# A change to a kernel

A Trainium2 kernel in raw Bass. Each change is traced through the code before it is run; then its result is given, and at the end why.

## The inputs

From the reference program:

~~~python
D_MODEL = 1024
BATCH = 1
SEQ = 256
DEPTH = 2
N_HEADS = 8
HEAD_DIM = 64
V_HEAD_DIM = 2 * HEAD_DIM
ATTN_QK_W = N_HEADS * 2 * HEAD_DIM
ATTN_V_W = N_HEADS * V_HEAD_DIM
Q_BLOCK = 128
CONV_W = 1024
CONV_K = 3
NUM_BUCKETS = 32
MAX_DISTANCE = 128
FF_DENSE = 2816
N_EXPERTS = 8
TOP_K = 2
FF_EXPERT = 3584
RMS_EPS = 1e-6
IN_W = 2 * ATTN_QK_W + ATTN_V_W + 3 * CONV_W + 2 * D_MODEL
N_DENSE_LAYERS = (DEPTH + 1) // 2
N_MOE_LAYERS = DEPTH // 2
kernel_name = "hybrid_diffattn_shortconv_moe_trunk"
_drawn_inputs = setup_inputs
def setup_inputs(seed: int = 0) -> dict:
    key = jax.random.key(seed)
    ks = jax.random.split(key, 17)
    f32 = jnp.float32
    nrm = lambda k, shape, s: (jax.random.normal(k, shape, f32) * s)
    x = jax.random.normal(ks[0], (BATCH, SEQ, D_MODEL), f32)
    rel_bias = nrm(ks[1], (NUM_BUCKETS, N_HEADS), 0.5)
    mix_norm_g = 1.0 + nrm(ks[2], (DEPTH, D_MODEL), 0.02)
    w_in = nrm(ks[3], (DEPTH, D_MODEL, IN_W), D_MODEL ** -0.5)
    lam_qk = nrm(ks[4], (DEPTH, 4, HEAD_DIM), 0.1)
    subln_g = 1.0 + nrm(ks[5], (DEPTH, V_HEAD_DIM), 0.02)
    conv_w = nrm(ks[6], (DEPTH, CONV_K, CONV_W), CONV_K ** -0.5)
    w_o_attn = nrm(ks[7], (DEPTH, ATTN_V_W, D_MODEL), ATTN_V_W ** -0.5)
    w_o_conv = nrm(ks[8], (DEPTH, CONV_W, D_MODEL), CONV_W ** -0.5)
    w_o = nrm(ks[9], (DEPTH, D_MODEL, D_MODEL), D_MODEL ** -0.5)
    ffn_norm_g = 1.0 + nrm(ks[10], (DEPTH, D_MODEL), 0.02)
    dense_w_gate_up = nrm(ks[11], (N_DENSE_LAYERS, D_MODEL, 2 * FF_DENSE), D_MODEL ** -0.5)
    dense_w_down = nrm(ks[12], (N_DENSE_LAYERS, FF_DENSE, D_MODEL), FF_DENSE ** -0.5)
    router_w = nrm(ks[13], (N_MOE_LAYERS, D_MODEL, N_EXPERTS), D_MODEL ** -0.5)
    expert_w_gate_up = nrm(ks[14], (N_MOE_LAYERS, N_EXPERTS, D_MODEL, 2 * FF_EXPERT), D_MODEL ** -0.5)
    expert_w_down = nrm(ks[15], (N_MOE_LAYERS, N_EXPERTS, FF_EXPERT, D_MODEL), FF_EXPERT ** -0.5)
    final_norm_g = 1.0 + nrm(ks[16], (D_MODEL,), 0.02)
    return {"x": x, "rel_bias": rel_bias, "mix_norm_g": mix_norm_g, "w_in": w_in,
            "lam_qk": lam_qk, "subln_g": subln_g, "conv_w": conv_w,
            "w_o_attn": w_o_attn, "w_o_conv": w_o_conv, "w_o": w_o,
            "ffn_norm_g": ffn_norm_g, "dense_w_gate_up": dense_w_gate_up,
            "dense_w_down": dense_w_down, "router_w": router_w,
            "expert_w_gate_up": expert_w_gate_up, "expert_w_down": expert_w_down,
            "final_norm_g": final_norm_g}
def setup_inputs(seed=0):
    import zlib
    import numpy as np
    out = dict(_drawn_inputs(seed))
    spreads = {}
    factors = {}
    for name, (base, spread) in spreads.items():
        noise = np.random.default_rng([zlib.crc32(name.encode()), seed]).standard_normal(out[name].shape)
        drawn = base * np.exp(spread * noise) if base else spread * noise
        out[name] = __import__('jax').numpy.asarray(drawn.astype(out[name].dtype))
    for name, factor in factors.items():
        out[name] = (out[name] * factor).astype(out[name].dtype)
    return out
~~~

## The kernel

This version passes the check below. Parts that the changes do not touch are left out, as marked.

~~~python
import math
from contextlib import ExitStack
import concourse.bass as bass
from concourse import mybir
P = 128
F32 = mybir.dt.float32
F32R = mybir.dt.float32r
I32 = mybir.dt.int32
ALU = mybir.AluOpType
ACT = mybir.ActivationFunctionType
AX = mybir.AxisListType.X
D = 1024
SEQ = 256
TT = SEQ // P
KC = D // P
# ... lines 16 to 21 left out
FE = 3584
EXPERTS = 8
CHUNK = 512
HALF = 2048
RAW = 6
# ... lines 27 to 29 left out
MSTEPS = FE // CHUNK
# ... lines 31 to 33 left out
NARROW = P // 2
LINE = 384
BIG = 1e30
MIX_HALVES = 44
DENSE_HALVES = 3 * FSTEPS
BLOCK_HALVES = 6 * MSTEPS
CYCLES = BLOCK_HALVES // RAW
MIX0 = (0, MIX_HALVES + DENSE_HALVES)
DENSE0 = MIX_HALVES
MOE0 = 2 * MIX_HALVES + DENSE_HALVES
# ... lines 44 to 73 left out
    uses, last, at, before_it = {b: 0 for b in (4, 5, 6, 7)}, {}, {}, {}
# ... lines 75 to 85 left out
NORM_AT = {0: 0, 1: MIX_HALVES, 2: MIX0[1], 3: MOE0}
# ... lines 87 to 90 left out
def build(nc, x, rel_bias, mix_norm_g, lam_qk, subln_g, conv_w, ffn_norm_g, router_w, final_norm_g,
          mix_slabs, dense_slabs, expert_slabs, bucket_of, out):
    lines = nc.dram_tensor("bias_lines", (HEADS, P, LINE), F32, kind="Internal").ap()
    with ExitStack() as ctx:
# ... lines 95 to 106 left out
        cT_lo = sb("cT_lo", [P, KC * SEQ], F32R)
# ... lines 108 to 127 left out
        before = sb("before", [P, P])
        ones = sb("ones", [P, P])
        iota_1 = sb("iota_1", [P, P])
        zero_r = sb("zero_r", [P, CHUNK], F32R)
# ... lines 132 to 151 left out
        earlier = sb("earlier", [P, EXPERTS, EXPERTS])
# ... lines 153 to 156 left out
        first = sb("first", [P, TT, EXPERTS])
# ... lines 158 to 176 left out
        bank = [ctx.enter_context(nc.psum_tensor(f"bank{b}", [P, CHUNK], F32)) for b in range(8)]
# ... lines 178 to 197 left out
        ffT_hi, ffT_lo = cT_hi[:, 0:CHUNK], cT_lo[:, 0:CHUNK]
        y_hi, y_lo = cT_hi[:, CHUNK:CHUNK + D], cT_lo[:, CHUNK:CHUNK + D]
        pick_r = cT_hi[:, 1536:1792].rearrange("p (t j) -> p t j", t=TT)
        spread_r = cT_hi[:, 1792:2048].rearrange("p (t j) -> p t j", t=TT)
# ... lines 202 to 208 stand in the diff
        silu_T, prod_T = rows[:, 0:SEQ], rows[:, SEQ:2 * SEQ]
        upper, iota_x, fold = wgt[:, 0:P], wgt[:, P:2 * P], wgt[:, 2 * P:2 * P + NARROW]
        col_no = squares[:, :, :].rearrange("p t e -> p (t e)")[:, 0:COLS * 2 * EXPERTS].rearrange(
# ... lines 212 to 218 left out
        landed = [sem(f"landed{i}") for i in range(RAW)]
        early_in = {MOE0 + i: sem(f"early_in{i}") for i in (3, 4)}
        hi_ready, lo_ready, half_used = sem("hi_ready"), sem("lo_ready"), sem("half_used")
# ... lines 222 to 249 left out
        e_silu, e_rows, e_turn, e_hi, e_lo = sem("e_silu"), sem("e_rows"), sem("e_turn"), sem("e_hi"), sem("e_lo")
# ... lines 251 to 255 left out
        col_ready, iota_ready, fold_ready = sem("col_ready"), sem("iota_ready"), sem("fold_ready")
# ... lines 257 to 271 left out
        def load_half(sp, n, src, cyc=0, slot_free=False):
            if n >= RAW and not slot_free:
                sp.wait_ge(lo_ready, n - RAW + 1 + RAW * cyc)
            sp.dma_start(w_raw[:, n % RAW, :], src).then_inc(landed[n % RAW], 16)
# ... lines 276 to 293 left out
        def split_hi(act, n, cyc=0):
# ... lines 295 to 305 left out
        def split_lo(eng, n, cyc=0):
            early = is_opening(n, cyc) and n in early_raw
            eng.wait_ge(hi_ready, n + 1 + RAW * cyc)
            if n >= MOE0 and n % RAW == 4:
                eng.tensor_tensor(in_pair(lo_slot(n)), in_pair(raw_of(n, early)), hi_slot(n),
                                  ALU.subtract).then_inc(lo_ready, 1)
            else:
                eng.tensor_tensor(lo_slot(n), raw_of(n, early), hi_slot(n), ALU.subtract).then_inc(lo_ready, 1)
        def product(pe, dst, hi, lo, whi, wlo, first, last):
            pe.matmul(dst, hi, whi, start=first, stop=False, skip_group_check=True)
            pe.matmul(dst, hi, wlo, start=False, stop=False, skip_group_check=True)
            return pe.matmul(dst, lo, whi, start=False, stop=last, skip_group_check=True)
        def half_parts(n, rows_, c):
            hi, lo = hi_slot(n), lo_slot(n)
# ... lines 320 to 366 left out
        def _(sp):
# ... lines 368 to 397 left out
            load_half(sp, n + DENSE_HALVES - 1, dense_slabs[DENSE_HALVES - 1])
            for s in range(MIX_HALVES):
                load_half(sp, MIX0[1] + s, mixer_source(1, s))
            def stream_expert(e, b, opening=False):
                def gate_up(i, m):
                    return one(expert_slabs, BLOCK_HALVES * e + 6 * m + i)
                def down_rows(i, m):
# ... lines 405 to 413 stand in the diff
                    job_in_bank(sp, 1, ("values", HEADS - 1), 7)
                    load_early(sp, MOE0 + 3, gate_up(3, 0))
                    sp.wait_ge(biased, DEPTH * HEADS)
# ... lines 417 to 438 stand in the diff
            with sp.Fori(1, last + 1) as b:
                e = sp.value_load(ctl_i[0:1, bass.ds(b + 1, 1)], min_val=0, max_val=EXPERTS - 1)
# ... lines 441 to 446 left out
        def _(pool):
# ... lines 448 to 465 left out
            def norm_split(q):
                pool.wait_ge(lo_ready, NORM_AT[q] + 1)
                split_lo(pool, NORM_AT[q] + 1)
# ... lines 469 to 474 left out
            def head_norm(head):
# ... lines 476 to 487 left out
                for t in range(TT):
                    pool.wait_ge(scaled, 2 * head + t + 1)
# ... lines 490 to 498 stand in the diff
                norm_split(2 * layer + 1)
            job_in_bank(pool, DEPTH - 1, ("turn_w", HEADS - 1), 6)
            chain(pool.memset(upper[:, 0:NARROW], 0.0))
            pool.memset(upper[:, NARROW:P], 1.0).then_inc(const_ready, 1)
            for c in range(COLS):
                chain(pool.memset(col_no[:, c, :], float(c)))
            for t in range(TT):
                pool.wait_ge(hr_hi_ready, t + 1)
                pool.tensor_tensor(hr_lo[:, t, :], hrow[:, t, :], hr_hi[:, t, :], ALU.subtract).then_inc(hr_lo_ready, 1)
# ... lines 508 to 570 left out
        def _(act):
            def bias_lines():
                for h in range(HEADS):
                    act.wait_ge(line_ps, h + 1)
                    act.activation(bias[:, h, :], bank[4 + h % 4][:, 0:LINE], ACT.Copy).then_inc(line_sb, 1)
                    if h == 0:
                        act.wait_ge(conv_ps, 1)
                        act.activation(convT[:, :, :, :].rearrange("p l w c -> p (l w c)"),
                                       bank[4][:, LINE:LINE + DEPTH * 3 * KC], ACT.Copy).then_inc(conv_sb, 1)
# ... lines 580 to 585 left out
            def norm_sums(q, t):
                if q == 0:
                    act.wait_ge(x_in[t], 16)
                elif t == 0:
                    act.wait_ge(hrow_ready, 2 * q)
                if q:
                    act.wait_ge(x_new, X_ADDS[q] - 2 * (TT - 1 - t))
                if q or t:
                    act.wait_ge(ss_ready, 2 * q + t)
                act.activation(part[:, :], X[:, t, :], ACT.Square,
                               accum_out=ssq[:, t:t + 1]).then_inc(ss_ready, 1)
            def norm_hi(q, t):
                for g in range(2):
                    act.wait_ge(norm_ps, 4 * q + 2 * t + g + 1)
# ... lines 600 to 611 stand in the diff
                    norm_sums(q, 1)
                norm_hi(q, 1)
# ... lines 614 to 617 left out
            def mixer(layer):
                n0 = MIX0[layer]
                for s in range(MIX_HALVES + 1):
                    if s < MIX_HALVES - 1:
                        split_hi(act, n0 + s + 2)
                    if s == 38 and layer == 1:
                        act.wait_ge(rtr_in, 16)
                        act.activation(rtr_parts[:, :, 0, :], rtr[:, :].rearrange("p (k e) -> p k e", e=EXPERTS),
                                       ACT.Copy).then_inc(rtr_hi_ready, 1)
# ... lines 627 to 642 left out
                    for u in range(UNITS):
# ... lines 644 to 649 left out
                        if kind != "cc":
                            act.wait_ge(half_used, n0 + s)
# ... lines 652 to 723 left out
            def dense():
                def silu(m):
                    for t in range(TT):
                        act.wait_ge(d_rows, 2 * m + 1)
                        act.activation(tok_c(part)[:, t, 0:FFW], bank[t][:, 0:FFW], ACT.Silu).then_inc(d_silu, 1)
                def turn_hi(m):
                    act.wait_ge(d_turn, m + 1)
                    act.activation(ffT_hi, bank[2][:, :], ACT.Copy).then_inc(d_hi, 1)
                n0 = DENSE0
                split_hi(act, n0 + 2)
                act.wait_ge(half_used, n0 + 2)
                silu(0)
                split_hi(act, n0 + 3)
                with act.Fori(0, (FSTEPS - 1) // 2) as it:
                    for i in range(2):
# ... lines 739 to 744 left out
                        act.wait_ge(half_used, n + 2 + RAW * it)
                        silu(m)
                turn_hi(FSTEPS - 1)
            def experts():
                act.wait_ge(hrow_ready, 8)
                for t in range(TT):
                    act.activation(hr_hi[:, t, :], hrow[:, t, :], ACT.Copy).then_inc(hr_hi_ready, 1)
# ... lines 752 to 755 left out
                act.activation(places[:, :, :].rearrange("p a e -> p (a e)"), bank[5][:, 0:3 * EXPERTS],
                               ACT.Copy).then_inc(places_out, 1)
                split_hi(act, MOE0 + 3)
                def gathered(g, i, two=False):
                    act.wait_ge(gather_ps, 4 * g + i + 1)
                    b, lo = (6, 0) if i == 0 else (3, NARROW)
                    if two:
                        act.activation(xg_two[:, 0:4, lo:lo + NARROW], bank_quads(b)[:, :, lo:lo + NARROW],
                                       ACT.Copy).then_inc(xg_act, 1)
                    else:
                        act.activation((xg_hi if i == 0 else xg_lo)[:, 0:CHUNK], bank[b][:, :],
                                       ACT.Copy).then_inc(xg_act, 1)
                def take_y(b):
                    act.wait_ge(half_used, MOE0 + BLOCK_HALVES * b)
                    act.wait_ge(spread_ready, 2 * b)
# ... lines 771 to 785 stand in the diff
                    act.activation(up_raw, bank[1][:, :], ACT.Copy).then_inc(e_rows, 1)
# ... lines 787 to 878 stand in the diff
                for i in (4, 5):
                    split_hi(act, MOE0 + i)
                wide_block(0, opening=True, next_narrow=True)
                act.wait_ge(route_ready, 1)
                last = act.value_load(ctl_i[0:1, 0:1], min_val=EXPERTS - 1, max_val=EXPERTS - 1 + SLOTS)
                with act.Fori(0, 2) as i:
# ... lines 885 to 905 left out
            act.wait_ge(e_rows, MSTEPS * EXPERTS)
# ... lines 907 to 911 left out
        def _(dve):
# ... lines 913 to 933 left out
            def add_sums(q, t):
                if t == 0:
                    dve.wait_ge(sum_ps, q)
                else:
                    dve.wait_ge(half_used, NORM_AT[q])
                for hf in range(2):
                    b = 4 + 2 * t + hf if q == 2 else 2 * hf + t
                    cols = slice(CHUNK * hf, CHUNK * (hf + 1))
                    dve.tensor_tensor(X[:, t, cols], X[:, t, cols], bank[b][:, :], ALU.add).then_inc(x_new, 1)
            def norm_lo(q, t):
                for g in range(2):
                    dve.wait_ge(hT_hi_ready, 4 * q + 2 * t + g + 1)
                    dve.tensor_tensor(k_tok(hT_lo)[:, 4 * g:4 * g + 4, P * t:P * t + P],
                                      bank_quads(NORM_BANK[q] + 2 * t + g),
# ... lines 948 to 953 stand in the diff
                if q:
                    add_sums(q, 1)
                    norm_lo(q, 0)
                norm_rows(q, 1)
                if q == 0:
                    split_lo(dve, 0)
                    norm_lo(q, 0)
                norm_lo(q, 1)
                dve.wait_ge(lo_ready, NORM_AT[q] + 2)
            def mixer(layer):
                n0 = MIX0[layer]
                for s in range(MIX_HALVES + 1):
# ... lines 966 to 983 left out
                    if s == 38 and layer == 1:
                        dve.wait_ge(rtr_hi_ready, 1)
                        dve.tensor_tensor(rtr_parts[:, :, 1, :], rtr[:, :].rearrange("p (k e) -> p k e", e=EXPERTS),
                                          rtr_parts[:, :, 0, :], ALU.subtract).then_inc(rtr_lo_ready, 1)
                    for u in range(UNITS):
# ... lines 989 to 994 left out
                        cols = slice(CHUNK * i, CHUNK * (i + 1))
# ... lines 996 to 1074 left out
                def gated(m):
                    for t in range(TT):
                        dve.wait_ge(d_silu, 2 * m + t + 1)
                        if t == 0:
                            dve.wait_ge(d_lo, m + 1)
                        dve.tensor_tensor(tok_c(rows)[:, t, 0:FFW], bank[t][:, FFW:2 * FFW], tok_c(part)[:, t, 0:FFW],
                                          ALU.mult).then_inc(d_rows, 1)
                def turn_lo(m):
                    dve.wait_ge(d_hi, m + 1)
                    dve.tensor_tensor(ffT_lo, bank[2][:, :], ffT_hi, ALU.subtract).then_inc(d_lo, 1)
# ... lines 1085 to 1098 left out
            def route():
# ... lines 1100 to 1149 left out
                dve.tensor_tensor(fold[:, :], ident[:, 0:NARROW], ident[:, NARROW:P], ALU.add).then_inc(fold_ready, 1)
            def experts():
# ... lines 1152 to 1168 left out
                def gathered(g, i, two=False):
                    dve.wait_ge(gather_ps, 4 * g + i + 1)
                    b, lo = (7, 0) if i == 1 else (6, NARROW)
                    if two:
                        dve.tensor_copy(xg_two[:, 4:KC, lo:lo + NARROW],
                                        bank_quads(b)[:, :, lo:lo + NARROW]).then_inc(xg_dve, 1)
                    else:
                        dve.tensor_copy((xg_hi if i == 1 else xg_lo)[:, CHUNK:D], bank[b][:, :]).then_inc(xg_dve, 1)
                def take_y(b):
                    for hf in range(2):
                        dve.wait_ge(y_hi_ready, 2 * b + hf + 1)
                        dve.scalar_tensor_tensor(out=y_lo[:, CHUNK * hf:CHUNK * (hf + 1)], in0=bank[4 + hf][:, :],
                                                 scalar=gate[:, 0:1], in1=y_hi[:, CHUNK * hf:CHUNK * (hf + 1)],
                                                 op0=ALU.mult, op1=ALU.subtract).then_inc(y_lo_ready, 1)
                def add_scattered(b, i):
                    t, hf = i // 2, i % 2
# ... lines 1185 to 1206 stand in the diff
                def next_pick(b):
                    dve.wait_ge(route_ready, 1)
                    dve.wait_ge(spread_ps, b + 1)
                    make_pick(b + 1)
# ... lines 1211 to 1289 stand in the diff
                for i in (4, 5):
                    split_lo(dve, MOE0 + i)
                wide_block(0, opening=True, next_narrow=True)
                dve.wait_ge(route_ready, 1)
                last = dve.value_load(ctl_i[0:1, 0:1], min_val=EXPERTS - 1, max_val=EXPERTS - 1 + SLOTS)
                with dve.Fori(0, 2) as i:
# ... lines 1296 to 1341 left out
        def _(pe):
# ... lines 1343 to 1362 left out
            def mixer(layer):
                n0 = MIX0[layer]
                def half(s, tiles, chunks=range(4)):
                    u, hf = unit_of(s)
                    hi, lo = {"conv": (k_tok(cT_hi), k_tok(cT_lo)),
                              "attn": (k_tok(aT_hi), k_tok(aT_lo))}.get(UNIT[u][0], (k_tok(hT_hi), k_tok(hT_lo)))
                    pe.wait_ge(lo_ready, n0 + s + 1)
                    for t in tiles:
                        for c in chunks:
                            k = 4 * hf + c
                            whi, wlo = half_parts(n0 + s, 4, c)
# ... lines 1374 to 1461 left out
            def dense():
# ... lines 1463 to 1482 left out
                def gate_up(n, cyc):
                    for hf in range(2):
                        pe.wait_ge(lo_ready, n + hf + 1 + RAW * cyc)
                        for t in range(TT):
                            ins = tile_half(n, hf, t)
                        ins.then_inc(half_used, 1)
# ... lines 1489 to 1495 left out
                def down(n, cyc, m, closing=False):
                    pe.wait_ge(lo_ready, n + 1 + RAW * cyc)
                    pe.wait_ge(d_lo, m + 2)
                    for t in range(TT):
                        for j in range(2):
                            whi, wlo = half_parts(n, 2, j)
                            at = slice(SEQ * j + P * t, SEQ * j + P * t + P)
                            for hf in range(2):
                                cols = slice(CHUNK * hf, CHUNK * (hf + 1))
# ... lines 1505 to 1520 left out
            def experts():
                pe.wait_ge(rtr_lo_ready, 1)
                hi, lo = k_tok(hT_hi), k_tok(hT_lo)
                for t in range(TT):
                    norm_turn(3, t)
                    pe.wait_ge(hT_lo_ready, 12 + 2 * (t + 1))
                    for k in range(KC):
                        at = slice(P * t, P * t + P)
# ... lines 1529 to 1552 left out
                def up_half(n, cyc, b, hf, two=False):
                    pe.wait_ge(lo_ready, n + hf + 1 + RAW * cyc)
                    for c in range(4):
                        k = 4 * hf + c
                        whi, wlo = half_parts(n + hf, 4, c)
                        at = slice(P * k, P * k + P)
                        if two:
                            ins = both_parts(bank[b][:, :], xg_two[:, k, :], whi, wlo, k == 0, k == KC - 1)
                        else:
                            ins = product(pe, bank[b][:, :], xg_hi[:, at], xg_lo[:, at], whi, wlo, k == 0, k == KC - 1)
                    ins.then_inc(half_used, 1)
                def up(n, cyc, b, two=False):
                    for hf in range(2):
                        up_half(n, cyc, b, hf, two)
                def both_parts(dst, x, whi, wlo, first, last):
                    pe.matmul(dst, x, whi, start=first, stop=False, skip_group_check=True)
# ... lines 1569 to 1587 stand in the diff
                        for j in range(2):
                            whi, wlo = half_parts(n + i, 2, j)
# ... lines 1590 to 1601 stand in the diff
                    bk = (6, 7, 3, 6)[i]
                    if i == 3:
                        pe.wait_ge(x_add, 4 * b + 1)
                    cols = slice(CHUNK * hf, CHUNK * (hf + 1))
                    pe.matmul(bank[bk][:, :], spread_r[:, t, :], y_hi[:, cols], start=True, stop=False)
                    pe.matmul(bank[bk][:, :], spread_r[:, t, :], y_lo[:, cols], start=False,
# ... lines 1608 to 1620 left out
                def block(b, two=False, opening=False, closing=False):
                    c = CYCLES * b
                    turned = fold_turn if two else turn
                    pe.wait_ge(xg_act, 2 * b + 2)
                    pe.wait_ge(xg_dve, 2 * b + 2)
                    if closing:
                        pe.wait_ge(xg_both, 1)
# ... lines 1628 to 1636 stand in the diff
                        pe.wait_ge(y_lo_ready, 2 * b)
                        for i in range(3):
                            scatter(b, i)
                    up(MOE0 + 6, c, 1, two)
# ... lines 1641 to 1665 stand in the diff
                block(5, two=True)
                with pe.Fori(6, last) as b:
                    block(b)
                block(last, two=True, closing=True)
# ... lines 1670 to 1696 left out
    both = np.concatenate([w[:, c0:c0 + n], w[:, ff + c0:ff + c0 + n]], axis=1)
# ... lines 1698 to 1700 left out
def weight_slabs(w_in, w_o_attn, w_o_conv, w_o, dense_w_gate_up, dense_w_down, expert_w_gate_up, expert_w_down):
    import numpy as np
    mix = np.empty((DEPTH, MIX_HALVES, P, HALF), np.float32)
    for layer in range(DEPTH):
# ... lines 1705 to 1717 left out
    for e in range(EXPERTS):
        for m in range(MSTEPS):
            at = BLOCK_HALVES * e + 6 * m
# ... lines 1721 to 1744 left out
~~~

## The check

Each version is built for the chip and then run in the instruction-level simulator with its race detector on. The run must end, and the outputs must be finite and agree with the reference within bounds. A version can fail by a data race, a semaphore race, a deadlock, NaN or inf, wrong values, a read of memory that it has not written, or a refusal by the build. The simulator fills memory that was never written with NaN and refuses most reads of bytes that still belong to an earlier tile.

## Change 1, to the kernel above

~~~diff
--- before.py
+++ after.py
@@ -202,7 +202,8 @@
         pick = prob[:, 0, 0:256].rearrange("p (t j) -> p t j", t=TT)
         xg_hi, xg_lo = hT_hi[:, 0:D], hT_lo[:, 0:D]
         hr_hi, hr_lo = tok_d(aT_hi), tok_d(aT_lo)
-        ffT_two = ffT_hi.rearrange("p (j s) -> p j s", s=P)
+        ff_hi, ff_lo = (ffT_hi, zero_r[:, :]), (ffT_lo, cT_lo[:, CHUNK + D:2 * CHUNK + D])
+        ff_two = [hi.rearrange("p (j s) -> p j s", s=P) for hi in ff_hi]
         xg_two = xg_hi.rearrange("p (k s) -> p k s", s=P)
         xg_lo_k = xg_lo.rearrange("p (k s) -> p k s", s=P)
         gate_raw, up_raw = part[:, 0:CHUNK], part[:, CHUNK:2 * CHUNK]
@@ -405,9 +406,9 @@
                     return one(expert_slabs, BLOCK_HALVES * e + 6 * m + 4 + i)
                 def load_step(m, cyc):
                     for i in range(4):
-                        load_half(sp, MOE0 + 4 + i, gate_up(i, m), cyc)
+                        load_half(sp, MOE0 + 8 + i, gate_up(i, m), cyc)
                     for i in range(2):
-                        load_half(sp, MOE0 + 8 + i, down_rows(i, m - 1), cyc)
+                        load_half(sp, MOE0 + 12 + i, down_rows(i, m - 2), cyc)
                 for i in range(3):
                     load_half(sp, MOE0 + i, gate_up(i, 0), CYCLES * b)
                 if opening:
@@ -417,22 +418,21 @@
                     load_early(sp, MOE0 + 4, gate_up(0, 1))
                     for i in range(1, 4):
                         load_half(sp, MOE0 + 4 + i, gate_up(i, 1))
-                    load_half(sp, MOE0 + 8, down_rows(0, 0))
-                    load_half(sp, MOE0 + 9, down_rows(1, 0), slot_free=True)
-                    load_half(sp, MOE0 + 10, gate_up(0, 2), slot_free=True)
-                    load_half(sp, MOE0 + 11, gate_up(1, 2))
-                    for i in range(2, 4):
-                        load_half(sp, MOE0 + 10 + i, gate_up(i, 2))
+                    for i in range(4):
+                        load_half(sp, MOE0 + 8 + i, gate_up(i, 2), slot_free=i in (1, 2))
                     for i in range(2):
-                        load_half(sp, MOE0 + 14 + i, down_rows(i, 1))
+                        load_half(sp, MOE0 + 12 + i, down_rows(i, 0))
                     with sp.Fori(3, MSTEPS) as m:
-                        load_step(m, m - 1)
+                        load_step(m, m - 2)
                 else:
                     load_half(sp, MOE0 + 3, gate_up(3, 0), CYCLES * b)
-                    with sp.Fori(1, MSTEPS) as m:
-                        load_step(m, CYCLES * b + m - 1)
-                for i in range(2):
-                    load_half(sp, MOE0 + BLOCK_HALVES - 2 + i, down_rows(i, MSTEPS - 1), CYCLES * b)
+                    for i in range(4):
+                        load_half(sp, MOE0 + 4 + i, gate_up(i, 1), CYCLES * b)
+                    with sp.Fori(2, MSTEPS) as m:
+                        load_step(m, CYCLES * b + m - 2)
+                for k in range(2):
+                    for i in range(2):
+                        load_half(sp, MOE0 + BLOCK_HALVES - 4 + 2 * k + i, down_rows(i, MSTEPS - 2 + k), CYCLES * b)
             stream_expert(0, 0, opening=True)
             sp.wait_ge(route_ready, 1)
             last = sp.value_load(ctl_i[0:1, 0:1], min_val=EXPERTS - 1, max_val=EXPERTS - 1 + SLOTS)
@@ -490,9 +490,7 @@
                     pool.tensor_tensor(arow[:, t, :], arow[:, t, :], gsub[:, head // HEADS, :],
                                        ALU.mult).then_inc(arow_ready, 1)
             for layer in range(DEPTH):
-                if layer:
-                    norm_split(2)
-                else:
+                if layer == 0:
                     pool.wait_ge(gsub_ready, 1)
                 for h in range(HEADS):
                     head_norm(HEADS * layer + h)
@@ -600,12 +598,17 @@
                     act.activation(k_tok(hT_hi)[:, 4 * g:4 * g + 4, P * t:P * t + P],
                                    bank_quads(NORM_BANK[q] + 2 * t + g), ACT.Copy).then_inc(hT_hi_ready, 1)
             def norm(q):
+                if q == 2:
+                    split_hi(act, NORM_AT[q] + 1)
                 norm_sums(q, 0)
                 if q == 0:
                     norm_sums(q, 1)
                     split_hi(act, 0)
                     norm_hi(q, 0)
                     split_hi(act, 1)
+                elif q == 2:
+                    norm_hi(q, 0)
+                    norm_sums(q, 1)
                 else:
                     split_hi(act, NORM_AT[q] + 1)
                     norm_hi(q, 0)
@@ -771,15 +774,17 @@
                     for hf in range(2):
                         act.activation(y_hi[:, CHUNK * hf:CHUNK * (hf + 1)], bank[4 + hf][:, :], ACT.Copy,
                                        scale=gate[:, 0:1]).then_inc(y_hi_ready, 1)
-                def silu(b, m):
+                def silu(b, m, at):
+                    act.wait_ge(half_used, at)
                     act.wait_ge(e_rows, MSTEPS * b + m + 1)
                     act.activation(part[:, 0:CHUNK], bank[0][:, :], ACT.Silu).then_inc(e_silu, 1)
-                def turn_hi(b, m):
+                def turn_hi(b, m, par):
                     act.wait_ge(e_turn, MSTEPS * b + m + 1)
-                    act.activation(ffT_hi, bank[2][:, :], ACT.Copy).then_inc(e_hi, 1)
+                    act.activation(ff_hi[par], bank[2][:, :], ACT.Copy).then_inc(e_hi, 1)
                 def take_gate(b, m, at):
                     act.wait_ge(half_used, at)
                     act.wait_ge(e_rows, MSTEPS * b + m + 1)
+                    act.wait_ge(e_turn, MSTEPS * b + m)
                     act.activation(gate_raw, bank[0][:, :], ACT.Copy).then_inc(e_silu, 1)
                 def take_up(at):
                     act.wait_ge(half_used, at)
@@ -787,92 +792,98 @@
                 def fold_silu(b, m):
                     act.wait_ge(e_turn, MSTEPS * b + m + 1)
                     act.activation(silu_T, bank[2][:, 0:SEQ], ACT.Silu).then_inc(f_silu, 1)
-                def fold_hi(i2, m):
+                def fold_hi(i2, m, par):
                     act.wait_ge(f_prod, MSTEPS * i2 + m + 1)
-                    act.activation(ffT_two[:, :, 0:NARROW], prod_T.rearrange("p (j s) -> p j s", s=NARROW),
+                    act.activation(ff_two[par][:, :, 0:NARROW], prod_T.rearrange("p (j s) -> p j s", s=NARROW),
                                    ACT.Copy).then_inc(e_hi, 1)
-                def begin(b):
-                    c = CYCLES * b
-                    split_hi(act, MOE0 + 4, c)
-                    take_y(b)
-                    split_hi(act, MOE0 + 5, c)
                 def spread_out(b):
                     act.wait_ge(spread_ps, b + 1)
                     act.activation(spread_r, bank[7][:, 0:SEQ].rearrange("p (t j) -> p t j", t=TT),
                                    ACT.Copy).then_inc(spread_ready, 1)
                     act.activation(gate[:, :], bank[7][:, SEQ:SEQ + 1], ACT.Copy).then_inc(spread_ready, 1)
-                def wide_silu(b, m):
-                    act.wait_ge(half_used, MOE0 + 2 + RAW * (CYCLES * b + m))
-                    silu(b, m)
+                def begin(b, c):
+                    split_hi(act, MOE0 + 3, c)
+                    split_hi(act, MOE0 + 4, c)
+                    take_y(b)
+                    split_hi(act, MOE0 + 5, c)
                 def wide_block(b, opening=False, next_narrow=False):
                     c = CYCLES * b
                     if not opening:
-                        begin(b)
-                    for i in (6, 7, 8):
+                        begin(b, c)
+                    split_hi(act, MOE0 + 6, c)
+                    silu(b, 0, MOE0 + 2 + RAW * c)
+                    for i in range(7, 11):
                         split_hi(act, MOE0 + i, c)
-                    act.wait_ge(half_used, MOE0 + 4 + BLOCK_HALVES * b)
-                    silu(b, 0)
-                    split_hi(act, MOE0 + 9, c)
-                    turn_hi(b, 0)
-                    def step(m, m1=False):
-                        cm = c + m
-                        for i in (4, 5, 6):
-                            split_hi(act, MOE0 + i, cm)
-                        wide_silu(b, m)
-                        for i in (7, 8):
-                            split_hi(act, MOE0 + i, cm)
-                        if m1:
-                            spread_out(b)
-                        split_hi(act, MOE0 + 9, cm)
-                        turn_hi(b, m)
-                    step(1, m1=True)
-                    with act.Fori(2, MSTEPS) as m:
-                        step(m)
+                    silu(b, 1, MOE0 + 6 + RAW * c)
+                    split_hi(act, MOE0 + 11, c)
+                    turn_hi(b, 0, 0)
+                    for i in range(12, 15):
+                        split_hi(act, MOE0 + i, c)
+                    spread_out(b)
+                    with act.Fori(0, 2) as it:
+                        for j in range(2):
+                            cm = c + 2 * it + j
+                            m = 2 * it + 2 + j
+                            silu(b, m, MOE0 + 10 + RAW * cm)
+                            split_hi(act, MOE0 + 15, cm)
+                            turn_hi(b, m - 1, (j + 1) % 2)
+                            for i in range(16, 21):
+                                split_hi(act, MOE0 + i, cm)
+                    silu(b, MSTEPS - 1, MOE0 + 34 + RAW * c)
+                    split_hi(act, MOE0 + 39, c)
+                    turn_hi(b, MSTEPS - 2, 1)
+                    for i in range(40, 44):
+                        split_hi(act, MOE0 + i, c)
+                    turn_hi(b, MSTEPS - 1, 0)
                     for i in (0, 2):
                         gathered(b + 1, i, next_narrow)
+                    split_hi(act, MOE0 + 44, c)
                 def narrow_block(b, i2, closing=False):
                     c = CYCLES * b
-                    begin(b)
+                    begin(b, c)
                     split_hi(act, MOE0 + 6, c)
+                    take_gate(b, 0, MOE0 + 2 + RAW * c)
                     split_hi(act, MOE0 + 7, c)
-                    take_gate(b, 0, MOE0 + 2 + BLOCK_HALVES * b)
                     split_hi(act, MOE0 + 8, c)
-                    take_up(MOE0 + 4 + BLOCK_HALVES * b)
-                    split_hi(act, MOE0 + 9, c)
-                    def step(m, m1=False, ahead=True):
-                        cm = c + m
-                        split_hi(act, MOE0 + 4, cm)
-                        if m1:
-                            fold_silu(b, 0)
-                        else:
-                            fold_hi(i2, m - 1)
-                        split_hi(act, MOE0 + 5, cm)
-                        if m1:
-                            fold_hi(i2, 0)
-                        take_gate(b, m, MOE0 + RAW * cm)
-                        if ahead:
-                            split_hi(act, MOE0 + 6, cm)
-                        take_up(MOE0 + 2 + RAW * cm)
-                        if ahead:
-                            split_hi(act, MOE0 + 7, cm)
-                            split_hi(act, MOE0 + 8, cm)
-                        if m1:
-                            spread_out(b)
-                        if ahead:
-                            split_hi(act, MOE0 + 9, cm)
-                        fold_silu(b, m)
-                    step(1, m1=True)
-                    if closing:
-                        with act.Fori(2, MSTEPS - 1) as m:
-                            step(m)
-                        step(MSTEPS - 1, ahead=False)
-                    else:
-                        with act.Fori(2, MSTEPS) as m:
-                            step(m)
+                    take_up(MOE0 + 4 + RAW * c)
+                    for i in range(9, 12):
+                        split_hi(act, MOE0 + i, c)
+                    fold_silu(b, 0)
+                    take_gate(b, 1, MOE0 + 6 + RAW * c)
+                    split_hi(act, MOE0 + 12, c)
+                    fold_hi(i2, 0, 0)
+                    take_up(MOE0 + 8 + RAW * c)
+                    split_hi(act, MOE0 + 13, c)
+                    split_hi(act, MOE0 + 14, c)
+                    spread_out(b)
+                    split_hi(act, MOE0 + 15, c)
+                    with act.Fori(0, 2) as it:
+                        for j in range(2):
+                            cm = c + 2 * it + j
+                            m = 2 * it + 2 + j
+                            fold_silu(b, m - 1)
+                            take_gate(b, m, MOE0 + 10 + RAW * cm)
+                            split_hi(act, MOE0 + 16, cm)
+                            fold_hi(i2, m - 1, (j + 1) % 2)
+                            take_up(MOE0 + 12 + RAW * cm)
+                            for i in range(17, 22):
+                                split_hi(act, MOE0 + i, cm)
+                    fold_silu(b, MSTEPS - 2)
+                    take_gate(b, MSTEPS - 1, MOE0 + 34 + RAW * c)
+                    split_hi(act, MOE0 + 40, c)
+                    fold_hi(i2, MSTEPS - 2, 1)
+                    take_up(MOE0 + 36 + RAW * c)
+                    split_hi(act, MOE0 + 41, c)
+                    if not closing:
+                        split_hi(act, MOE0 + 42, c)
+                        split_hi(act, MOE0 + 43, c)
+                    fold_silu(b, MSTEPS - 1)
+                    if not closing:
                         gathered(b + 1, 0)
-                    fold_hi(i2, MSTEPS - 1)
+                    fold_hi(i2, MSTEPS - 1, 0)
                     if not closing:
                         gathered(b + 1, 2)
+                        split_hi(act, MOE0 + 44, c)
                 act.wait_ge(moe_init, 1)
                 for i in (0, 2):
                     gathered(0, i)
@@ -948,6 +959,8 @@
                                       k_tok(hT_hi)[:, 4 * g:4 * g + 4, P * t:P * t + P],
                                       ALU.subtract).then_inc(hT_lo_ready, 1)
             def norm(q):
+                if q == 2:
+                    split_lo(dve, NORM_AT[q] + 1)
                 if q:
                     add_sums(q, 0)
                 norm_rows(q, 0)
@@ -1185,22 +1198,23 @@
                     dve.wait_ge(scatter_ps, 4 * b + i + 1)
                     dve.tensor_tensor(X[:, t, CHUNK * hf:CHUNK * (hf + 1)], X[:, t, CHUNK * hf:CHUNK * (hf + 1)],
                                       bank[(6, 7, 3, 6)[i]][:, :], ALU.add).then_inc(x_add, 1)
-                def gated(b, m):
+                def gated(b, m, at):
+                    dve.wait_ge(half_used, at)
                     dve.wait_ge(e_silu, MSTEPS * b + m + 1)
                     dve.wait_ge(e_lo, MSTEPS * b + m + 1)
                     dve.tensor_tensor(rows[:, 0:CHUNK], bank[1][:, :], part[:, 0:CHUNK], ALU.mult).then_inc(e_rows, 1)
-                def turn_lo(b, m):
+                def turn_lo(b, m, par):
                     dve.wait_ge(e_hi, MSTEPS * b + m + 1)
-                    dve.tensor_tensor(ffT_lo, bank[2][:, :], ffT_hi, ALU.subtract).then_inc(e_lo, 1)
+                    dve.tensor_tensor(ff_lo[par], bank[2][:, :], ff_hi[par], ALU.subtract).then_inc(e_lo, 1)
                 def fold_prod(b, i2, m):
                     dve.wait_ge(f_silu, MSTEPS * i2 + m + 1)
                     dve.tensor_tensor(prod_T, bank[2][:, SEQ:2 * SEQ], silu_T, ALU.mult).then_inc(f_prod, 1)
-                def fold_lo(b, m):
+                def fold_lo(b, m, par):
                     dve.wait_ge(e_hi, MSTEPS * b + m + 1)
-                    dve.tensor_tensor(ffT_two[:, :, NARROW:P], prod_T.rearrange("p (j s) -> p j s", s=NARROW),
-                                      ffT_two[:, :, 0:NARROW], ALU.subtract).then_inc(e_lo, 1)
-                def begin(b):
-                    c = CYCLES * b
+                    dve.tensor_tensor(ff_two[par][:, :, NARROW:P], prod_T.rearrange("p (j s) -> p j s", s=NARROW),
+                                      ff_two[par][:, :, 0:NARROW], ALU.subtract).then_inc(e_lo, 1)
+                def begin(b, c):
+                    split_lo(dve, MOE0 + 3, c)
                     split_lo(dve, MOE0 + 4, c)
                     take_y(b)
                     split_lo(dve, MOE0 + 5, c)
@@ -1211,79 +1225,85 @@
                 def wide_block(b, opening=False, next_narrow=False):
                     c = CYCLES * b
                     if not opening:
-                        begin(b)
-                    for i in (6, 7, 8):
+                        begin(b, c)
+                    for i in range(6, 9):
                         split_lo(dve, MOE0 + i, c)
-                    gated(b, 0)
-                    split_lo(dve, MOE0 + 9, c)
-                    turn_lo(b, 0)
-                    def step(m, m1=False):
-                        cm = c + m
-                        split_lo(dve, MOE0 + 4, cm)
-                        split_lo(dve, MOE0 + 5, cm)
-                        if m1 and not opening:
-                            for i in range(3):
-                                add_scattered(b, i)
-                        split_lo(dve, MOE0 + 6, cm)
-                        gated(b, m)
-                        split_lo(dve, MOE0 + 7, cm)
-                        if m1 and not opening:
-                            add_scattered(b, 3)
-                        split_lo(dve, MOE0 + 8, cm)
-                        if m1:
-                            next_pick(b)
-                        split_lo(dve, MOE0 + 9, cm)
-                        turn_lo(b, m)
-                    step(1, m1=True)
-                    with dve.Fori(2, MSTEPS) as m:
-                        step(m)
+                    gated(b, 0, MOE0 + 4 + RAW * c)
+                    for i in range(9, 12):
+                        split_lo(dve, MOE0 + i, c)
+                    turn_lo(b, 0, 0)
+                    if not opening:
+                        for i in range(3):
+                            add_scattered(b, i)
+                    split_lo(dve, MOE0 + 12, c)
+                    gated(b, 1, MOE0 + 8 + RAW * c)
+                    split_lo(dve, MOE0 + 13, c)
+                    if not opening:
+                        add_scattered(b, 3)
+                    split_lo(dve, MOE0 + 14, c)
+                    next_pick(b)
+                    split_lo(dve, MOE0 + 15, c)
+                    with dve.Fori(0, 2) as it:
+                        for j in range(2):
+                            cm = c + 2 * it + j
+                            m = 2 * it + 2 + j
+                            turn_lo(b, m - 1, (j + 1) % 2)
+                            split_lo(dve, MOE0 + 16, cm)
+                            gated(b, m, MOE0 + 12 + RAW * cm)
+                            for i in range(17, 22):
+                                split_lo(dve, MOE0 + i, cm)
+                    turn_lo(b, MSTEPS - 2, 1)
+                    split_lo(dve, MOE0 + 40, c)
+                    gated(b, MSTEPS - 1, MOE0 + 36 + RAW * c)
+                    for i in range(41, 44):
+                        split_lo(dve, MOE0 + i, c)
+                    turn_lo(b, MSTEPS - 1, 0)
                     for i in (1, 3):
                         gathered(b + 1, i, next_narrow)
+                    split_lo(dve, MOE0 + 44, c)
                 def narrow_block(b, i2, closing=False):
                     c = CYCLES * b
                     if closing:
                         dve.wait_ge(xg_act, 2 * b + 2)
                         dve.wait_ge(xg_dve, 2 * b + 2)
                         dve.tensor_copy(xg_two[:, :, NARROW:P], xg_lo_k[:, :, NARROW:P]).then_inc(xg_both, 1)
-                    begin(b)
-                    for i in (6, 7, 8, 9):
+                    begin(b, c)
+                    for i in range(6, 12):
                         split_lo(dve, MOE0 + i, c)
-                    def step(m, m1=False, ahead=True):
-                        cm = c + m
-                        split_lo(dve, MOE0 + 4, cm)
-                        if m1:
-                            fold_prod(b, i2, 0)
-                        else:
-                            fold_lo(b, m - 1)
-                        split_lo(dve, MOE0 + 5, cm)
-                        if m1:
-                            fold_lo(b, 0)
-                            for i in range(3):
-                                add_scattered(b, i)
-                        if ahead:
-                            for i in (6, 7):
+                    fold_prod(b, i2, 0)
+                    for i in range(3):
+                        add_scattered(b, i)
+                    split_lo(dve, MOE0 + 12, c)
+                    fold_lo(b, 0, 0)
+                    split_lo(dve, MOE0 + 13, c)
+                    add_scattered(b, 3)
+                    split_lo(dve, MOE0 + 14, c)
+                    if not closing:
+                        next_pick(b)
+                    split_lo(dve, MOE0 + 15, c)
+                    with dve.Fori(0, 2) as it:
+                        for j in range(2):
+                            cm = c + 2 * it + j
+                            m = 2 * it + 2 + j
+                            fold_prod(b, i2, m - 1)
+                            split_lo(dve, MOE0 + 16, cm)
+                            fold_lo(b, m - 1, (j + 1) % 2)
+                            for i in range(17, 22):
                                 split_lo(dve, MOE0 + i, cm)
-                        if m1:
-                            add_scattered(b, 3)
-                        if ahead:
-                            split_lo(dve, MOE0 + 8, cm)
-                        if m1 and not closing:
-                            next_pick(b)
-                        if ahead:
-                            split_lo(dve, MOE0 + 9, cm)
-                        fold_prod(b, i2, m)
-                    step(1, m1=True)
-                    if closing:
-                        with dve.Fori(2, MSTEPS - 1) as m:
-                            step(m)
-                        step(MSTEPS - 1, ahead=False)
-                    else:
-                        with dve.Fori(2, MSTEPS) as m:
-                            step(m)
+                    fold_prod(b, i2, MSTEPS - 2)
+                    split_lo(dve, MOE0 + 40, c)
+                    fold_lo(b, MSTEPS - 2, 1)
+                    split_lo(dve, MOE0 + 41, c)
+                    if not closing:
+                        split_lo(dve, MOE0 + 42, c)
+                        split_lo(dve, MOE0 + 43, c)
+                    fold_prod(b, i2, MSTEPS - 1)
+                    if not closing:
                         gathered(b + 1, 1)
-                    fold_lo(b, MSTEPS - 1)
+                    fold_lo(b, MSTEPS - 1, 0)
                     if not closing:
                         gathered(b + 1, 3)
+                        split_lo(dve, MOE0 + 44, c)
                 make_pick(0, rest_only=True)
                 for i in (1, 3):
                     gathered(0, i)
@@ -1569,19 +1589,21 @@
                     return pe.matmul(dst, x, wlo, start=False, stop=last, skip_group_check=True)
                 def turn(b, m):
                     pe.wait_ge(e_rows, MSTEPS * b + m + 2)
+                    pe.wait_ge(e_lo, MSTEPS * b + m + 1)
                     for j in range(4):
                         ins = pe.transpose(bank[2][:, P * j:P * j + P], rows[:, P * j:P * j + P], ident[:, :])
                     ins.then_inc(e_turn, 1)
                 def fold_turn(b, m):
                     pe.wait_ge(e_silu, MSTEPS * b + m + 1)
                     pe.wait_ge(e_rows, MSTEPS * b + m + 2)
+                    pe.wait_ge(e_lo, MSTEPS * b + m + 1)
                     for i, raw in enumerate((gate_raw, up_raw)):
                         for j in range(4):
                             at = SEQ * i + NARROW * j
                             ins = pe.matmul(bank[2][:, at:at + NARROW], raw[:, P * j:P * j + P], fold[:, :],
                                             start=True, stop=True, skip_group_check=True)
                     ins.then_inc(e_turn, 1)
-                def down(n, cyc, b, m, two=False, first=False):
+                def down(n, cyc, b, m, par, two=False, first=False):
                     pe.wait_ge(e_lo, MSTEPS * b + m + 2)
                     for i in range(2):
                         pe.wait_ge(lo_ready, n + i + 1 + RAW * cyc)
@@ -1590,12 +1612,13 @@
                             at = slice(P * (2 * i + j), P * (2 * i + j) + P)
                             for hf in range(2):
                                 cols = slice(CHUNK * hf, CHUNK * (hf + 1))
+                                start = first and i + j == 0
                                 if two:
-                                    ins = both_parts(bank[4 + hf][:, :], ffT_hi[:, at], whi[:, cols], wlo[:, cols],
-                                                     first and i + j == 0, False)
+                                    ins = both_parts(bank[4 + hf][:, :], ff_hi[par][:, at], whi[:, cols], wlo[:, cols],
+                                                     start, False)
                                 else:
-                                    ins = product(pe, bank[4 + hf][:, :], ffT_hi[:, at], ffT_lo[:, at],
-                                                  whi[:, cols], wlo[:, cols], first and i + j == 0, False)
+                                    ins = product(pe, bank[4 + hf][:, :], ff_hi[par][:, at], ff_lo[par][:, at],
+                                                  whi[:, cols], wlo[:, cols], start, False)
                         ins.then_inc(half_used, 1)
                 def scatter(b, i):
                     t, hf = i // 2, i % 2
@@ -1628,9 +1651,8 @@
                     up(MOE0, c, 0, two)
                     up(MOE0 + 2, c, 1, two)
                     pe.wait_ge(e_silu, MSTEPS * b + 1)
-                    up_half(MOE0 + 4, c, 0, 0, two)
+                    up(MOE0 + 4, c, 0, two)
                     turned(b, 0)
-                    up_half(MOE0 + 4, c, 0, 1, two)
                     if opening:
                         pe.wait_ge(places_out, 1)
                     else:
@@ -1641,25 +1663,29 @@
                     if not opening:
                         scatter(b, 3)
                     spread(b, opening)
-                    down(MOE0 + 8, c, b, 0, two, first=True)
-                    turned(b, 1)
-                    with pe.Fori(2, MSTEPS) as m:
-                        cm = c + m - 1
-                        up(MOE0 + 4, cm, 0, two)
-                        up(MOE0 + 6, cm, 1, two)
-                        down(MOE0 + 8, cm, b, m - 1, two)
-                        turned(b, m)
+                    def step(n, m, cyc, par, first=False):
+                        pe.wait_ge(e_silu, MSTEPS * b + m)
+                        up(n, cyc, 0, two)
+                        turned(b, m - 1)
+                        up(n + 2, cyc, 1, two)
+                        down(n + 4, cyc, b, m - 2, par, two, first)
+                    step(MOE0 + 8, 2, c, 0, first=True)
+                    with pe.Fori(0, 2) as it:
+                        for j in range(2):
+                            step(MOE0 + 14 + 6 * j, 2 * it + 3 + j, c + 2 * it, (j + 1) % 2)
+                    turned(b, MSTEPS - 1)
                     if not closing:
                         pe.wait_ge(spread_ready, 2 * b + 2)
                         if not opening:
                             pe.wait_ge(x_add, 4 * b + 4)
                         gather(b + 1)
-                    down(MOE0 + BLOCK_HALVES - 2, c, b, MSTEPS - 1, two)
-                pe.wait_ge(fold_ready, 1)
+                    down(MOE0 + BLOCK_HALVES - 4, c, b, MSTEPS - 2, 1, two)
+                    down(MOE0 + BLOCK_HALVES - 2, c, b, MSTEPS - 1, 0, two)
                 gather(0)
                 block(0, opening=True)
                 pe.wait_ge(route_ready, 1)
                 last = pe.value_load(ctl_i[0:1, 0:1], min_val=EXPERTS - 1, max_val=EXPERTS - 1 + SLOTS)
+                pe.wait_ge(fold_ready, 1)
                 with pe.Fori(0, 2) as i:
                     block(2 * i + 1, two=True)
                     block(2 * i + 2)
~~~

### Trace

1. Hunks in diff order.
 - Buffers: `ff_hi`/`ff_lo` become pairs. Parity 1 is `zero_r` and `cT_lo[:, 1536:2048]`; `ff_two` views both hi parts.
 - SP: expert halves are streamed as gate_up(0), gate_up(1), gate_up(2), down(0), gate_up(3), down(1), and so on.
 - Pool and the norms: `norm_split(2)` leaves Pool; ACT and DVE split half NORM_AT[2]+1 at the head of `norm(2)`. `norm_hi(2,0)` moves before `norm_sums(2,1)`.
 - ACT and DVE experts: new orders, `at` thresholds on `half_used`, parities, split 3 in `begin`, split 44 at a block's end.
 - PE: turns gain `e_lo` waits, down runs two steps behind, loops unroll by two, and the `fold_ready` wait moves after block 0.

2. Constants. MSTEPS = 7, BLOCK_HALVES = 42, CYCLES = 7, MOE0 = 88+33 = 121. In offsets from MOE0, the PE uses gate/up at 0-3, 4-7, 8-11, down(0) at 12,13, then 14-17 and down(1) at 18,19. The last `step` has n = 14+6+12 = 32 (32-35) with down(4) at 36,37. Then down(5) is at 38,39 and down(6) at 40,41. SP: m=2 loads 8-11 with `down_rows(i, 0)` at 12,13; m=6 has cyc 4 and loads 32-35, with down(4) at 36,37. The tail is 42-4+2k+i = 38..41 with rows 5 and 6. The contents match.

3. Opening SP. The slots left free by early halves 3 and 4 belong to 9 and 10, and `slot_free=i in (1, 2)` names exactly those. Load 8 first waits `lo_ready` for MOE0+3, which also retires MOE0-3 and MOE0-2. Load 11 waits as usual. The `Fori(3, MSTEPS)` starts at m-2 = 1, hence 14. No slot is overwritten early.

4. Coverage of splits. Wide ACT: 3,4,5 in `begin`, 6, 7-10, 11, 12-14, then 15 and 16-20 per trip for four trips (up to 38), 39, 40-43, 44. Wide DVE: 6-8, 9-11, 12, 13, 14, 15, four times 16-21 (up to 39), 40, 41-43, 44. Narrow matches on both engines, stopping at 41 when closing. The next block's 0,1,2 are 42,43,44, and `begin` starts at 3. All counts stay in order, DVE alone raising `lo_ready` here.

5. Could the split waits deadlock? The body of `split_hi` is left out. Fixed slots in loops of period six, and the old order that split 8 before its first SiLU, imply six slots: split n needs half n-6 used. Wide: silu(0) needs halves 0,1; splits 7-10 need halves up to 4, which the PE reaches after `e_silu` 7b+1. silu(1) needs `half_used` 6 and gated(0). Split 11 needs half 5. `turned(b, 0)` needs gated(0), which comes after split_lo 8. Split 12 needs half 6, used after turn 0 and the scatters; DVE adds those before its own split 12. Split 14 needs half 8. The PE gets there by silu(1), already issued, and `spread` does not wait for `spread_out` in the printed lines. This closes.

6. Middle trip, it=0, j=0. silu(2) waits 10 (gate halves 8,9); split 15; turn_hi(1) waits turn 1, which needs gated(1) and turn_lo(0), both earlier on DVE. gated(2) waits 12. Split 20 needs half 14, reached because `step` m=3 needs only silu(2). Split 21 follows silu(3) at 16. Last: silu(6) at 34, gated(6) at 36, split 43 needs half 37, down(4) is before turn 6, and split 44 needs half 38, after `gather`. Each is reachable.

7. Narrow. take_gate(0) at 2, take_up(0) at 4, fold_silu(0), take_gate(1) at 6, split 12, fold_hi(0), take_up(1) at 8. fold_prod(0) comes after split_lo 11, which needs half 5 only. Turn 1 waits take_up(1) and fold_lo(0), both free to finish. In the loop, split 21 needs half 15, gated by take_gate(2), already issued. At the end split 43 needs half 37; down(4) waits `e_lo` 7b+6, supplied by fold_lo(4). Closing omits 42-44 on both engines, so nobody waits for a load never sent.

8. Is bank 2 overwritten too soon? Turn m now waits `e_lo` 7b+m+1, the value after turn_lo(m-1) or fold_lo(m-1). That covers both readers, since turn_lo waits `e_hi`. The seed value 1 existed: the old gated(0,0) waited for it.

9. Banks 0 and 1. `step` waits `e_silu` 7b+m, silu(m-1), before refilling bank 0. Bank 1 is refilled after turn m-1, whose `e_rows` 7b+m+1 is gated(m-1) or take_up(m-1). Covered.

10. ff pairs. Writes: m=0 parity 0, then (j+1)%2 gives 1,0,1,0 for m=1..4, 5 at 1, 6 at 0. PE reads: 0; 1,0,1,0; 1; 0. Write m overwrites what down(m-2) read. Turn m is issued after down(m-2), and the Trainium skill's TensorE page says matmuls complete in program order, so `e_turn` implies those reads ended. Across blocks, turn 0 follows down(6).

11. `part`, `rows`, `silu_T`. take_gate(m) now waits `e_turn` 7b+m, so fold_turn(m-1) has read `gate_raw` and `up_raw`. silu(m) waits gated(m-1). gated(m) waits `e_lo` after turn m-1, so `rows` is free. fold_silu(m) comes behind the turn that waited fold_lo(m-1), hence behind fold_prod(m-1); fold_prod(m) follows fold_hi(m-1) through ACT order and `f_silu`.

12. New storage. `cT_lo` has 8*256 = 2048 columns, so 1536:2048 is in bounds, and `y_lo` ends at 1536. `zero_r` is [P, 512] F32R, legal as an SBUF matmul operand. In the expert blocks it is first written by turn_hi(0,1), after `turned(0, 1)`. Any later user needing zeros is not in a printed line; earlier PE readers are ordered by `e_turn`. The hi part is written before turn_lo reads it; the narrow form fills both 64-column parts before down.

13. Accumulation. down(0) has `first=True`, starting only at i+j == 0 on banks 4 and 5; `take_y` is finished because of `y_lo_ready` 2b. The later pieces accumulate, so sums keep their meaning.

14. norm(2). ACT split_hi(78) needs earlier dense halves only, then norm_sums(2,0). DVE split_lo(78) precedes `add_sums`, whose producer on PE does not need it. Pool's old wait for `lo_ready` 78 shows half 77 was split elsewhere; that line is left out. norm_hi(2,0) needs token tile 0 only, and DVE reaches it without ss of tile 1. norm_sums(2,1) is still issued once.

15. `fold_ready`. `fold` is read only in `fold_turn`, first in block 1, after the moved wait. Block 0's `up` waits `xg_dve`, after DVE's route. Whether `gather(0)` had leaned on the wait is in left-out lines with its pick wait.

16. Weighing. No printed line shows a fault. The riskiest new access is the parity-1 write to `zero_r`; `act.wait_ge(e_turn, MSTEPS * b + m + 1)` closes it against down(m-2). The remaining doubt is hidden users of `zero_r`, the moved wait before `gather(0)`, and the hidden split counts. A pass is expected.

Verdict before the run: it passes the check (chance of passing: 80 in 100).

### Result

The version passed the check. It also gave the right result on a Trainium2 chip.

## Why change 1 passed

A near version failed with a data race:

~~~text
PsumBankConflict: PSUM bank conflict (core 0): DVE READ(bank1) and the earlier PE WRITE(bank1) both use PSUM bank 1, partitions 0-31, and nothing orders them: the earlier instruction is PE instruction #3494 and engine DVE is only synchronized with PE instructions through #3482.
Prior Instruction I-9844 :  PE Matmult out=[dt.float32@bank1_set:[[512, 128], [1, 512]]] in=[dt.float32r@hT_set+3584:[[4096, 128], [1, 512]], dt.float32r@hT_set+2944:[[4096, 128], [1, 128]]] start_tensor_calc=False stop_tensor_calc=True tile_size=(128, 128) tile_position=(0, 0)  update:S[half_used]++1
[cut]
~~~

From that version to this one (the hunks that bear on the fault; 3 others are left out):

~~~diff
--- before.py
+++ after.py
@@ -1199,5 +1199,6 @@
                     dve.tensor_tensor(X[:, t, CHUNK * hf:CHUNK * (hf + 1)], X[:, t, CHUNK * hf:CHUNK * (hf + 1)],
                                       bank[(6, 7, 3, 6)[i]][:, :], ALU.add).then_inc(x_add, 1)
-                def gated(b, m):
+                def gated(b, m, at):
+                    dve.wait_ge(half_used, at)
                     dve.wait_ge(e_silu, MSTEPS * b + m + 1)
                     dve.wait_ge(e_lo, MSTEPS * b + m + 1)
@@ -1228,5 +1229,5 @@
                     for i in range(6, 9):
                         split_lo(dve, MOE0 + i, c)
-                    gated(b, 0)
+                    gated(b, 0, MOE0 + 4 + RAW * c)
                     for i in range(9, 12):
                         split_lo(dve, MOE0 + i, c)
@@ -1236,5 +1237,5 @@
                             add_scattered(b, i)
                     split_lo(dve, MOE0 + 12, c)
-                    gated(b, 1)
+                    gated(b, 1, MOE0 + 8 + RAW * c)
                     split_lo(dve, MOE0 + 13, c)
                     if not opening:
@@ -1249,16 +1250,16 @@
                             turn_lo(b, m - 1, (j + 1) % 2)
                             split_lo(dve, MOE0 + 16, cm)
-                            gated(b, m)
+                            gated(b, m, MOE0 + 12 + RAW * cm)
                             for i in range(17, 22):
                                 split_lo(dve, MOE0 + i, cm)
                     turn_lo(b, MSTEPS - 2, 1)
                     split_lo(dve, MOE0 + 40, c)
-                    gated(b, MSTEPS - 1)
+                    gated(b, MSTEPS - 1, MOE0 + 36 + RAW * c)
                     for i in range(41, 44):
                         split_lo(dve, MOE0 + i, c)
                     turn_lo(b, MSTEPS - 1, 0)
-                    split_lo(dve, MOE0 + 44, c)
                     for i in (1, 3):
                         gathered(b + 1, i, next_narrow)
+                    split_lo(dve, MOE0 + 44, c)
                 def narrow_block(b, i2, closing=False):
                     c = CYCLES * b
~~~

The change lets SiLU start earlier. The old `act.wait_ge(half_used, MOE0 + 4 + BLOCK_HALVES * b)`, and `wide_silu` for later steps, held `e_silu` until both gate and up halves were used. That covered DVE's read of bank 1. The new `silu(b, 0, MOE0 + 2 + RAW * c)` proves bank 0 only, so `gated` must prove bank 1 itself: `dve.wait_ge(half_used, at)`. The thresholds fit: 4 follows halves 0-3, 8 follows 4-7, 12 follows 8-11, and 36 follows 32-35.

The near version lacked this wait. Its message names a DVE read of bank 1 against a PE matmul that increments `half_used`: the last product of a wide `up`. PE was known through #3482, and #3494 is 12 matmuls later, one half of four chunks by three products. This fits `gated(b, 0)`, likely the pair: halves 0-2 were proved by SiLU and the earlier splits, half 3 was not. The message does not name the call.

The rule comes from the message, and the Trainium skill's PSUM page agrees: two engines on one bank and quadrant must be ordered. On a chip that page gives `PSUM_COLLISION` and wrong reads; the near version there is not run. Moving split 44 behind `gathered` does not bear on this message.

The trace in hindsight. The forecast was right, but the trace closed the central risk only in passing. Step 6 quotes "gated(2) waits 12" as a progress check. Step 9 covers refilling banks 0 and 1, and never asks whether PE has finished writing bank 1 before DVE reads it. Step 16 ranks `zero_r` first, while the near failure lay in bank 1. One statement in step 1 is false: it says `norm_hi(2,0)` moves before `norm_sums(2,1)`, but the old `else` branch already had that order. What moved on ACT is `split_hi(act, NORM_AT[q] + 1)`, now ahead of `norm_sums(q, 0)`; the verdict does not hang on it. Steps 2 (the dense count), 5 (the body of `split_hi`), 12 (other `zero_r` users), 14 and 15 rested partly on left-out lines. The pass settles, for the simulator, the doubts over `zero_r`, the `fold_ready` move and the split counts; the chip gave the right result too.

To carry over. When a producer's wait is lowered so that it starts after fewer matmuls, list every engine that relied on its semaphore to know that a second PSUM bank was complete. Check that each such reader now waits on a count that includes that bank's last matmul.
